# A change to a kernel

A Trainium2 kernel in raw Bass. Each change is traced through the code before it is run; then its result is given, and at the end why.

## The inputs

From the reference program:

~~~python
D_MODEL = 1024
BATCH = 1
SEQ = 512
DEPTH = 1
CHUNK = 64
QUERY_BLOCK = 2 * CHUNK
SB_HEADS = 8
SB_HEAD_DIM = 64
SB_WIDTH = SB_HEADS * SB_HEAD_DIM
CONV_GROUPS = 8
CONV_WIDTH = D_MODEL // 2
CONV_K = 3
N_BRANCHES = 2
IN_WIDTH = 3 * SB_WIDTH + 3 * CONV_WIDTH + N_BRANCHES * D_MODEL
PEER_HEADS = 8
PEER_QUERY_DIM = 256
PEER_HALF = PEER_QUERY_DIM // 2
N_KEYS = 128
N_EXPERTS = N_KEYS * N_KEYS
PEER_TOPK = 16
PEER_TOKEN_BLOCK = 128
RMS_EPS = 1e-6
kernel_name = 'hybrid_stickbreak_shortconv_peer'
_drawn_inputs = setup_inputs
def setup_inputs(seed: int = 0) -> dict:
    key = jax.random.key(seed)
    ks = jax.random.split(key, 16)
    f32 = jnp.float32
    nrm = lambda k, shape, s: jax.random.normal(k, shape, f32) * s
    return {
        'x': nrm(ks[0], (BATCH, SEQ, D_MODEL), 1.0),
        'norm_mix': 1.0 + nrm(ks[1], (DEPTH, D_MODEL), 0.02),
        'w_in': nrm(ks[2], (DEPTH, D_MODEL, IN_WIDTH), D_MODEL ** -0.5),
        'conv_w': nrm(ks[3], (DEPTH, CONV_K, 1, CONV_WIDTH), CONV_K ** -0.5),
        'conv_b': nrm(ks[4], (DEPTH, CONV_WIDTH), 0.01),
        'w_branch_a': nrm(ks[5], (DEPTH, SB_WIDTH, D_MODEL), SB_WIDTH ** -0.5),
        'w_branch_b': nrm(ks[6], (DEPTH, CONV_WIDTH, D_MODEL), CONV_WIDTH ** -0.5),
        'w_out': nrm(ks[7], (DEPTH, D_MODEL, D_MODEL), D_MODEL ** -0.5),
        'norm_ffn': 1.0 + nrm(ks[8], (DEPTH, D_MODEL), 0.02),
        'w_q': nrm(ks[9], (DEPTH, D_MODEL, PEER_HEADS * PEER_QUERY_DIM), D_MODEL ** -0.5),
        'sub_keys': nrm(ks[10], (DEPTH, PEER_HEADS, 2, N_KEYS, PEER_HALF), PEER_HALF ** -0.5),
        'expert_u': nrm(ks[11], (DEPTH, N_EXPERTS, D_MODEL), D_MODEL ** -0.5),
        'expert_v': nrm(ks[12], (DEPTH, N_EXPERTS, D_MODEL), PEER_HEADS ** -0.5),
        'final_norm': 1.0 + nrm(ks[13], (D_MODEL,), 0.02),
    }
def setup_inputs(seed=0):
    import zlib
    import numpy as np
    out = dict(_drawn_inputs(seed))
    spreads = {}
    factors = {'conv_b': 4.98, 'final_norm': 7.535, 'norm_ffn': 2.675}
    for name, (base, spread) in spreads.items():
        noise = np.random.default_rng([zlib.crc32(name.encode()), seed]).standard_normal(out[name].shape)
        drawn = base * np.exp(spread * noise) if base else spread * noise
        out[name] = __import__('jax').numpy.asarray(drawn.astype(out[name].dtype))
    for name, factor in factors.items():
        out[name] = (out[name] * factor).astype(out[name].dtype)
    return out
~~~

## The kernel

This version passes the check below. Parts that the changes do not touch are left out, as marked.

~~~python
from contextlib import ExitStack
import numpy as np
import concourse.bass as bass
from concourse import mybir
F = mybir.dt.float32
R = mybir.dt.float32r
U32 = mybir.dt.uint32
ALU = mybir.AluOpType
ACT = mybir.ActivationFunctionType
X = mybir.AxisListType.X
ds = bass.ds
P = 128
T = 512
D = 1024
NB = T // P
C = D // P
SBW = 512
CW = 512
HEADS = 8
PAIRS = HEADS // 2
HD = 64
CT = CW // P
KEYS = 128
LISTS = 16
TOPK = 16
EPS = 1e-6
NEG = -3.0e38
FAR = -1.0e30
NEWTON = -0.5
KB = 1024
PRIMED = 1
AHEAD = 4
# ... lines 33 to 36 left out
ROW = {0: 0, 1: 512, 3: 896, 2: 1024}
ZW = 1280
DB = NB - 1
DT = DB * P
SPARSE = NB - 1
SLOTS = HEADS * TOPK
STEPS = KEYS
RING, RING_D = 5, 7
class Map:
    def __init__(self, nc, base):
        self.nc, self.base = nc, base
    def put(self, name, kb, shape, dt=F):
        return self.nc.alloc_sbuf_tensor_at(name, shape, dt, offset=self.base + int(kb * KB))
def mix_program(nc, sem, psum, m, a, acc, sT, const, u_raw, u_in, u_view, ut_full, score, rank, gain, st):
# ... lines 51 to 93 left out
    SCORE_AT = ({0: (zt[0], 0), 1: (zt[1], 0), 3: (zt[1], 3 * P), 2: (zt[2], 0)},
                {0: (pj[2], 0), 1: (tp, 0), 3: (tp, 3 * P), 2: (pj[1], 0)})
    S = {n: sem(n) for n in (
# ... lines 97 to 114 left out
    def mix_sync(sp_):
# ... lines 116 to 119 left out
        def load(slot, r, src):
            sp_.wait_ge(S["consts"], 1)
            sp_.wait_ge(w_lo[slot], r + PRIMED)
            n = src.shape[1]
            sp_.dma_start(raw[slot][:, 0:n, :], src).then_inc(raw_in[slot], 16)
# ... lines 125 to 145 left out
        for i in range(3):
            sp_.dma_start(u_raw[i][:].unsqueeze(1), u_view[:, i:i + 1, :]).then_inc(u_in[i], 16)
    def mix_gpsimd(pool):
        nc.gpsimd.memset(ones[:], 1.0)
        nc.gpsimd.memset(zeros[:], 0.0)
        nc.gpsimd.iota(count[:], pattern=[[1, P]], base=0, channel_multiplier=0).then_inc(S["made"], 1)
        pool.wait_ge(S["made"], 1)
        nc.gpsimd.tensor_copy(iota[:], count[:])
        for out_, in_, op, fill, step, per in (
# ... lines 155 to 160 left out
        last.then_inc(S["consts"], 1)
        pool.wait_ge(S["consts"], 1)
        nc.gpsimd.tensor_copy(tri_r[:], tri[:])
        nc.gpsimd.tensor_copy(ones_r[:], ones[:]).then_inc(S["sum_consts"], 1)
        def split(slot, r):
            pool.wait_ge(w_hi[slot], r + 1)
            nc.gpsimd.tensor_tensor(wl[slot][:], raw[slot][:], wh[slot][:].bitcast(F),
                                    ALU.subtract).then_inc(w_lo[slot], 1)
# ... lines 169 to 177 left out
    def mix_tensor(pe):
        def chunk(out, slot, hi, lo, i, at, first, last):
            for n, (w, x) in enumerate(((wh, hi), (wh, lo), (wl, hi))):
                done = nc.tensor.matmul(out, w[slot][:, at, :], x[:, i, :],
                                        start=(first and n == 0), stop=(last and n == 2))
            return done
        def three_pass(out, slot, hi, lo, chunks, w0=0):
            for i in range(chunks):
                last = chunk(out, slot, hi, lo, i, w0 + i, i == 0, i == chunks - 1)
            return last
        def project(slot, r, hi, lo):
            pe.wait_ge(w_lo[slot], r + 1 + PRIMED)
            pe.wait_ge(taken[slot], r)
            three_pass(pj[slot][:], slot, hi, lo, C).then_inc(tile_done[slot], 1)
        def norm_transposes(c, blocks):
            for b in blocks:
                last = nc.tensor.transpose(nb_ring[c % len(nb_ring)][:, b * P:(b + 1) * P],
                                           xn[:, b, c * P:(c + 1) * P], ident[:])
            if b == NB - 1:
                last.then_inc(S["xT_full"], 1)
        def norm_project(first, r, parts):
# ... lines 199 to 207 left out
            for c in range(C):
                for n, x in enumerate((xh, xl)):
                    pe.wait_ge(S[("xT_hi", "xT_lo")[n]], first + c + 1)
                    nc.tensor.matmul(pj[0][:], wh[0][:, c, :], x[:, c, :], start=(c == 0 and n == 0), stop=False)
                if c == 0:
                    ready, more, blocks = parts[-1]
# ... lines 214 to 234 left out
        def sums(p, e):
            pe.wait_ge(S["sp_lo"], p * 2 + e + 1)
            pe.wait_ge(S["z_copied"], p * 2 + 2)
            pe.wait_ge(S["t_used"], p * 2 + e + PRIMED)
            for kb, o in ROW.items():
                for jb in range(kb, NB):
                    for half in (sph, spl):
                        last = nc.tensor.matmul(
                            zt[o // T][:, o % T + (jb - kb) * P:o % T + T - kb * P], (tri_r if jb == kb else ones_r)[:],
                            half[:, e, ROW[jb]:ROW[jb] + T - jb * P], start=(jb == kb and half is sph),
                            stop=(jb == NB - 1 and half is spl))
            last.then_inc(S["t_full"], 1)
        def outputs(p):
            pe.wait_ge(S["av_lo"], p + PRIMED)
            pe.wait_ge(S["v_ready"], p + 1)
            pe.wait_ge(S["att_ready"], p * 2 + 2)
            for kb in range(NB):
                for e in range(2):
                    h = slice(e * HD, (e + 1) * HD)
                    last = nc.tensor.matmul(av[h, kb * P:], v[:, kb, h], z[:, e, ROW[kb]:ROW[kb] + T - kb * P],
                                            start=(kb == 0), stop=(kb == NB - 1))
            last.then_inc(S["av_full"], 1)
        def transpose_v(p):
            pe.wait_ge(taken[2], p * 2 + 1)
            for b in range(NB):
                last = nc.tensor.transpose(tp[:, b * P:(b + 1) * P], vT[:, b * P:(b + 1) * P], ident[:])
            last.then_inc(S["vT_full"], 1)
# ... lines 262 to 266 left out
        def pair(p, r, before=None):
# ... lines 268 to 286 left out
        def gated(r, before=None):
# ... lines 288 to 309 left out
        def transpose_keys(g):
            for q in range(4):
                last = nc.tensor.transpose(zt[1 + g % 2][:, q * P:(q + 1) * P], key[:, 4 * g + q, :], ident[:])
            last.then_inc(S["key_T"], 1)
        def transpose_out(slot, i):
            pe.wait_ge(taken[slot], i + (L4 + 1))
            pe.wait_ge(S["x_added"], i * 2 + slot + PRIMED)
            for b in range(NB):
                last = nc.tensor.transpose(tp[:, b * P:(b + 1) * P], ot[slot][:, b * P:(b + 1) * P], ident[:])
            last.then_inc(S["oT_full"], 1)
# ... lines 320 to 342 left out
        def score_list(slot, i):
            pe.wait_ge(taken[slot], i + (L4 + C // 2 + 1))
            pe.wait_ge(S["s_out"], i * 2 + PRIMED)
            at = slice(i * 2 + slot, i * 2 + slot + 1) if isinstance(i, int) else ds(i * 2 + slot, 1)
            for b in range(NB):
                last = nc.tensor.matmul(zt[slot][:, b * P:(b + 1) * P], ot[slot][:, b * P:(b + 1) * P],
                                        keyT[:, at, :], start=True, stop=True)
            last.then_inc(S["s_full"], 1)
# ... lines 351 to 365 left out
        def norm_hi(first, gain):
            for c in range(C):
                act.wait_ge(S["xT_full"], first + c + 1)
                nc.scalar.activation(xh[:, c, :], nb_ring[c % 4][:], ACT.Copy,
                                     scale=vecs[:, gain + c:gain + c + 1]).then_inc(S["xT_hi"], 1)
        def copy_scores(p, e):
            act.wait_ge(S["z_full"], p + 1)
            for b, n in enumerate((T, T, ZW - 2 * T)):
                bank, at = SCORE_AT[e][(0, 1, 2)[b]]
                last = nc.scalar.activation(z[:, e, b * T:b * T + n], bank[:, at:at + n], ACT.Copy)
            last.then_inc(S["z_copied"], 1)
        def softplus(p, e):
            act.wait_ge(S["abs_done"], p * 2 + e + 1)
            nc.scalar.activation(sp[:, e, :], sp[:, e, :], ACT.Exp, scale=-1.0).then_inc(S["soft_done"], 1)
            act.wait_ge(S["soft_done"], p * 4 + 2 * e + 1)
            nc.scalar.activation(sp[:, e, :], sp[:, e, :], ACT.Ln, bias=1.0).then_inc(S["soft_done"], 1)
        def softplus_hi(p, e):
            act.wait_ge(S["sp_ready"], p * 2 + e + 1)
            nc.scalar.activation(sph[:, e, :], sp[:, e, :], ACT.Copy).then_inc(S["sp_hi"], 1)
        def exps(p, e):
            act.wait_ge(S["arg_ready"], p * 2 + e + 1)
            nc.scalar.activation(z[:, e, :], z[:, e, :], ACT.Exp).then_inc(S["att_ready"], 1)
        def attention_hi(p):
            act.wait_ge(S["av_full"], p + 1)
            nc.scalar.activation(ath[:, ds(p, 1), :] if not isinstance(p, int) else ath[:, p:p + 1, :],
                                 av[:], ACT.Copy).then_inc(S["av_hi"], 1)
        def take(slot, r, out, func=ACT.Copy, scale=1.0):
            act.wait_ge(tile_done[slot], r + 1)
            nc.scalar.activation(out, pj[slot][:], func, scale=scale).then_inc(taken[slot], 1)
        def high(slot, r):
            act.wait_ge(raw_in[slot], r * 16 + 16)
            act.wait_ge(tile_done[slot], r)
            nc.scalar.activation(wh[slot][:], raw[slot][:], ACT.Copy).then_inc(w_hi[slot], 1)
        def both_highs(c):
            act.wait_ge(S["raw_b"], c * 16 + 16)
            high(2, c + (PAIRS + CT))
# ... lines 402 to 420 left out
        def conv_hi(t):
            at = slice(t, t + 1) if isinstance(t, int) else ds(t, 1)
            act.wait_ge(S["cv_y"], t + 1)
            nc.scalar.activation(cvh[:, at, :], cy[:].unsqueeze(1), ACT.Copy).then_inc(S["cv_hi"], 1)
        def pair(p, r, before=None):
# ... lines 426 to 452 left out
        def gated(r, c, before=None):
# ... lines 454 to 472 left out
        gated(R0, 0, before=PAIRS - 1)
        with act.Fori(R0 + 1, L4) as r:
            gated(r, r - R0)
        def take_keys(g):
            act.wait_ge(S["key_T"], g + 1)
            nc.scalar.activation(keyT[:, 4 * g:4 * g + 4, :], zt[1 + g % 2][:], ACT.Copy).then_inc(S["key_ready"], 1)
# ... lines 479 to 503 left out
        def take_query(i, slot):
            act.wait_ge(S["s_full"], i * 2 + PRIMED)
            take(slot, i + (L4 + C // 2), ot[slot][:])
        def copy_list(i, slot):
            act.wait_ge(S["s_full"], i * 2 + (slot + 1 + PRIMED))
            at = slice(i * 2 + slot, i * 2 + slot + 1) if isinstance(i, int) else ds(i * 2 + slot, 1)
            nc.scalar.activation(score[:, :, at, :], zt[slot][:].rearrange("p (b o k) -> p b o k", b=NB, o=1),
                                 ACT.Copy).then_inc(S["s_out"], 1)
# ... lines 512 to 527 left out
        def last_list():
            take_query(L6 + 1, 1)
            copy_list(L6 + 1, 0)
            copy_list(L6 + 1, 1)
        return last_list
    def mix_vector(dve):
        done = [0]
        def chain(ins):
            done[0] += 1
            ins.then_inc(S["vchain"], 1)
            dve.wait_ge(S["vchain"], done[0])
        def scales(nth, blocks):
            va, r, t = (x[:, blocks] for x in (var, rs, tmp))
            nc.vector.tensor_scalar(va, ss[:, 0, blocks], 1.0 / D, EPS, ALU.mult, ALU.add).then_inc(S["var_ready"], 1)
            dve.wait_ge(S["root_ready"], nth)
            chain(nc.vector.reciprocal(r, r))
            chain(nc.vector.tensor_tensor(t, r, r, ALU.mult))
            chain(nc.vector.tensor_tensor(t, t, va, ALU.mult))
            nc.vector.scalar_tensor_tensor(r, t, -3.0, r, ALU.add, ALU.mult).then_inc(S["scales"], 1)
            dve.wait_ge(S["scales"], nth)
        def scaled(b, columns):
            nc.vector.tensor_scalar(xn[:, b, columns], acc[:, b, columns], rs[:, b:b + 1], None,
                                    ALU.mult).then_inc(S["xn_ready"], 1)
        def squares(half, blocks, columns):
            for b in blocks:
                nc.vector.scalar_tensor_tensor(scrap[:, b, columns], acc[:, b, columns], 1.0, acc[:, b, columns], ALU.mult,
                                               ALU.mult, accum_out=ss[:, half, b:b + 1]).then_inc(S["sq_done"], 1)
        def norm_lo(first, gain):
            for c in range(C):
                dve.wait_ge(S["xT_hi"], first + c + 1)
                nc.vector.scalar_tensor_tensor(xl[:, c, :], nb_ring[c % 4][:], vecs[:, gain + c:gain + c + 1],
                                               xh[:, c, :].bitcast(F), ALU.mult,
                                               ALU.subtract).then_inc(S["xT_lo"], 1)
# ... lines 561 to 576 left out
        def take_v(p):
            dve.wait_ge(S["vT_full"], p + 1)
            nc.vector.tensor_copy(v[:], tp[:].rearrange("p (b f) -> p b f", b=NB)).then_inc(S["v_ready"], 1)
        def diagonals(x, e):
            return (x[:, e, 0:2 * T].rearrange("p (b q) -> p b q", b=2)[:, :, 0:P],
                    x[:, e, ROW[3]:ROW[3] + 2 * P].rearrange("p (b q) -> p b q", b=2))
        def wide(mask):
            return mask[:].unsqueeze(1).broadcast_to([P, 2, P])
        def magnitudes(p, e):
            dve.wait_ge(S["z_copied"], p * 2 + e + 1)
            nc.vector.scalar_tensor_tensor(sp[:, e, :], z[:, e, :], -1.0, z[:, e, :], ALU.mult,
                                           ALU.max).then_inc(S["abs_done"], 1)
        def soft(p, e):
            dve.wait_ge(S["soft_done"], p * 4 + 2 * e + 2)
            nc.vector.scalar_tensor_tensor(sp[:, e, :], z[:, e, :], 0.0, sp[:, e, :], ALU.max,
                                           ALU.add).then_inc(S["vmax"], 1)
            dve.wait_ge(S["vmax"], p * 2 + e + 1)
            for part in diagonals(sp, e):
                last = nc.vector.tensor_tensor(part, part, wide(causal), ALU.mult)
            last.then_inc(S["sp_ready"], 1)
        def soft_lo(p, e):
            dve.wait_ge(S["sp_hi"], p * 2 + e + 1)
            nc.vector.tensor_tensor(spl[:, e, :], sp[:, e, :], sph[:, e, :].bitcast(F), ALU.subtract).then_inc(S["sp_lo"], 1)
        def arguments(p):
            for e in range(2):
                dve.wait_ge(S["t_full"], p * 2 + e + 1)
                for b, n in enumerate((T, T, ZW - 2 * T)):
                    last = nc.vector.tensor_tensor(z[:, e, b * T:b * T + n], z[:, e, b * T:b * T + n],
                                                   zt[b][:, 0:n], ALU.subtract)
                last.then_inc(S["t_used"], 1)
                dve.wait_ge(S["t_used"], p * 2 + e + 1 + PRIMED)
                for part in diagonals(z, e):
                    last = nc.vector.scalar_tensor_tensor(part, part, 0.0, wide(gap), ALU.min, ALU.add)
                last.then_inc(S["arg_ready"], 1)
        def attention_lo(p):
            dve.wait_ge(S["av_hi"], p + 1)
            at = slice(p, p + 1) if isinstance(p, int) else ds(p, 1)
            nc.vector.tensor_tensor(atl[:, at, :], av[:].unsqueeze(1), ath[:, at, :].bitcast(F),
                                    ALU.subtract).then_inc(S["av_lo"], 1)
        wcol = m.put("wcol", 198.5, [P, 4])
        def convolve(t):
            def step(n, ins):
                ins.then_inc(S["conv"], 1)
                dve.wait_ge(S["conv"], t * 3 + n)
# ... lines 621 to 635 left out
        def pair(p, before=None):
            if before is not None:
                arguments(before)
                attention_lo(before)
            magnitudes(p, 0)
            take_v(p)
            soft(p, 0)
            magnitudes(p, 1)
            soft_lo(p, 0)
            soft(p, 1)
            soft_lo(p, 1)
            convolve(p)
# ... lines 648 to 662 left out
        def add_out(c):
            dve.wait_ge(S["oT_full"], c + 1 + PRIMED)
            part = acc[:, :, slice(c * P, c * P + P) if isinstance(c, int) else ds(c * P, P)]
            nc.vector.tensor_tensor(part, part, tp[:].rearrange("p (b f) -> p b f", b=NB),
                                    ALU.add).then_inc(S["x_added"], 1)
# ... lines 668 to 685 left out
        for h in range(HEADS - 1):
            dve.wait_ge(S["s_out"], h * 2 + 2 + PRIMED)
            for k in range(12 if h < HEADS - 2 else AHEAD):
                rank(dve, h, k)
    programs = {"sync": mix_sync, "gpsimd": mix_gpsimd, "tensor": mix_tensor, "scalar": mix_scalar, "vector": mix_vector}
    return programs, S["s_out"], tile_done[0], L4 + C // 2 + LISTS // 2
def rank_stage(nc, sem, m, score):
# ... lines 693 to 700 left out
    EACH = 33
    best8, rest8 = slice(0, 8), slice(8, 16)
    flat_c, flat_l = (t[:].rearrange("p u x y -> p u (x y)") for t in (cand, cleft))
    def rank(dve, g, k):
# ... lines 705 to 714 left out
        if k == 0:
            for i, q, row, _ in parts:
                v.max(top[:, i, q, best8], row).then_inc(ranked, 1)
        elif k == 1:
            dve.wait_ge(ranked, n0 + 4)
            for i, q, row, place in parts:
                v.max_index(place[:, best8], top[:, i, q, best8], row).then_inc(ranked, 1)
        elif k == 2:
            for i, q, row, _ in parts:
                v.match_replace(left[:, i, q, :], top[:, i, q, best8], row, NEG).then_inc(ranked, 1)
        elif k == 3:
            dve.wait_ge(ranked, n0 + 12)
            for i, q, _, _ in parts:
                v.max(top[:, i, q, rest8], left[:, i, q, :]).then_inc(ranked, 1)
        elif k == 4:
            dve.wait_ge(ranked, n0 + 16)
            for i, q, _, place in parts:
                v.max_index(place[:, rest8], top[:, i, q, rest8], left[:, i, q, :]).then_inc(ranked, 1)
        elif k == 5:
            v.tensor_tensor(cand[:], top[:, :, 0, :].unsqueeze(3).broadcast_to([P, 2, TOPK, TOPK]),
                            top[:, :, 1, :].unsqueeze(2).broadcast_to([P, 2, TOPK, TOPK]), ALU.add).then_inc(ranked, 1)
        elif k == 6:
            dve.wait_ge(ranked, n0 + 21)
            for i in range(2):
                v.max(bests[i][:, best8], flat_c[:, i, :]).then_inc(ranked, 1)
        elif k == 7:
            dve.wait_ge(ranked, n0 + 23)
            for i in range(2):
                v.match_replace(flat_l[:, i, :], bests[i][:, best8], flat_c[:, i, :], NEG).then_inc(ranked, 1)
        elif k == 8:
            for i in range(2):
                v.max_index(pos[:, i, best8], bests[i][:, best8], flat_c[:, i, :]).then_inc(ranked, 1)
        elif k == 9:
            dve.wait_ge(ranked, n0 + 25)
            for i in range(2):
                v.max(bests[i][:, rest8], flat_l[:, i, :]).then_inc(ranked, 1)
        elif k == 10:
            dve.wait_ge(ranked, n0 + 29)
            for i in range(2):
                v.max_index(pos[:, i, rest8], bests[i][:, rest8], flat_l[:, i, :]).then_inc(ranked, 1)
        elif k == 11:
            dve.wait_ge(ranked, n0 + 31)
            v.tensor_single_scalar(both_picks[:, :, 0, :], pos[:], 4, ALU.logical_shift_right).then_inc(ranked, 1)
# ... lines 758 to 760 left out
ROUNDS = KEYS // G4 // 2
FIRST, EVERY = 12, 36
EACH_BLOCK = P // 8
BATCHES = DT // 8
def hot_step(k):
    return FIRST + EVERY * (k // EACH_BLOCK) + 2 * (k % EACH_BLOCK) + 2
HOT = {hot_step(k): k for k in range(BATCHES)}
SPREAD = {hot_step(k) + 2 + h: 2 * k + h for k in range(BATCHES) for h in range(2)}
GATHER = {hot_step(k) + 3 + h: 2 * k + h for k in range(BATCHES) for h in range(2)}
SEND = {hot_step(4 * q + 3) + 4: q for q in range(BATCHES // 4)}
AHEAD_AT = (12, 13, 14, 15, 19, 20, 22, 23)
KEYED = {SPARSE: (4, 5, 6, 7), 0: (8, 9, 10, 11)}
RANKED = (AHEAD, 9, 14, 19, 24)
GATED_IN = {5: (SPARSE, 0)}
EXPS = {8: (SPARSE, 0)}
GATED_OUT = {10: SPARSE, 11: 0}
# ... lines 777 to 782 left out
KEY_STEP = {n: (b, p) for b, steps in KEYED.items() for p, n in enumerate(steps)}
IN_UP = 120
def rows_of(n):
# ... lines 786 to 790 left out
    if n == FIRST + 3:
        return 1
    if FIRST + 2 <= n < FIRST + 2 + EVERY + 24 and t < 24:
        return t % 4 // 3
    if n > FIRST + EVERY * 2 and (n % 16 == 15 or n > 117 and n % 2):
        return 1
    return 2
def rows_done(n):
    if n < 128:
        return min(IN_UP, sum(rows_of(i) for i in range(n + 1)))
    z = n - 127
    return IN_UP + 4 * z if z <= 2 else SLOTS + (z - 2) * SLOTS // (2 * ROUNDS - 3)
def ring_plan():
    plan, users = [], {}
    for x in range(2 * SLOTS):
        k = x % RING if x < SLOTS else (x - SLOTS) % RING_D
        before = users.setdefault(k, [])
        plan.append((k, before[-1] + 1 if before else 0, len(before) + 1))
        before.append(x)
    return plan
PLAN = ring_plan()
def experts_program(nc, sem, psum, m, a, acc, sT, const, score, rank_of, gain, st, hd, gd, raw, u_in, u_view, ut_full, shared, out):
# ... lines 813 to 829 left out
    acc3 = acc[:, SPARSE, :].rearrange("p (c f) -> p c f", c=C)
    index = m.put("index", 111, [P, SLOTS], U32)
    weight = m.put("weight", 111.5, [P, SLOTS])
    dots = m.put("dots", 186, [P, SLOTS])
    gate3 = m.put("gate3", 186.5, [P, SLOTS])
    ring = [m.put(f"ring{i}", kb, [P, D]) for i, kb in enumerate((187.75, 191.75, 195.75, 199.75, 203.75, 104, 180))]
    v_raw = [m.put(f"v_raw{i}", 52 + 16 * i, [P, G4, D]) for i in range(2)]
    vh = [m.put(f"vh{i}", kb, [P, G4, D], R) for i, kb in enumerate((112, 84))]
    vl = [m.put(f"vl{i}", kb, [P, G4, D], R) for i, kb in enumerate((128, 16))]
    dh = [m.put(f"dh{i}", kb, [P, G4, DT]) for i, kb in enumerate((144, 168))]
    dg = [m.put(f"dg{i}", kb, [P, DT // 32, G4, 32]) for i, kb in enumerate((150, 174))]
    wh = [m.put(f"dwh{i}", kb, [P, G4, DT], R) for i, kb in enumerate((156, 32))]
    wl = [m.put(f"dwl{i}", kb, [P, G4, DT], R) for i, kb in enumerate((162, 38))]
# ... lines 843 to 855 left out
    S = {n: sem(n) for n in (
# ... lines 857 to 859 left out
    row_in = [sem(f"row_in{i}") for i in range(RING_D)]
    v_in, dg_in, dh_in, v_hi, v_lo, w_f, w_hi, w_lo, mm_done = (
        [sem(f"d_{n}{i}") for i in range(2)] for n in ("v_in", "g_in", "h_in", "v_hi", "v_lo", "w_f", "w_hi", "w_lo", "mm_done"))
    Z = {n: sem("d_" + n) for n in "fn_in fn_neg sum_full sq root vchain scales normed half out var added".split()}
    hv = hd.rearrange("i (r s) t -> i r s t", s=2)
# ... lines 865 to 868 left out
    HALF = STEPS // 2
    ORDER = {SPARSE: 0, 0: 1, 1: 2, 2: 3}
    def experts_sync(sp_):
# ... lines 872 to 875 left out
        def load(r, buffers=range(4)):
            for s in buffers:
                sp_.wait_ge(ut_full[s % 2], r * 2 + s // 2)
                sp_.dma_start(raw[s][:].unsqueeze(1), uv[:, ds(r, 1), s, :]).then_inc(u_in[s], 16)
        def load_rows(s, at):
            sp_.dma_start(v_raw[s][:].rearrange("p j d -> p (j d)").unsqueeze(1), vv[:, at, :]).then_inc(v_in[s], 16)
        def load_part(s, j):
            sp_.dma_start(v_raw[s][:, j:j + 1, :], vv[:, s:s + 1, j * D:(j + 1) * D]).then_inc(v_part[s], 16)
        def send(q):
            sp_.wait_ge(S["g_sum"], 8 * q + 8 + PRIMED)
            sp_.dma_start(gd[:, :, :].rearrange("b p x -> p b x")[:, q:q + 1, :],
                          grid[:].rearrange("p j n -> p (j n)").unsqueeze(1)).then_inc(S["g_out"], 16)
        def load_acts(s, at):
            sp_.dma_start(dh[s][:].rearrange("p j t -> p (j t)").unsqueeze(1), hg[:, at, :]).then_inc(dh_in[s], 16)
        def load_gates(s, at):
            sp_.dma_start(dg[s][:].rearrange("p b j n -> p b (j n)"),
                          gv[:, :, at, :].rearrange("p b o x -> p b (o x)")).then_inc(dg_in[s], 16)
        sp_.wait_ge(last_tile, tiles)
        load(0, range(3, 4))
        for r in range(1, STEPS // 4):
            load(r, range(2))
            if 4 * r - 4 in SEND:
                send(SEND[4 * r - 4])
            load(r, range(2, 4))
            if r in AHEAD_AT:
                i = AHEAD_AT.index(r)
                if i in (0, G4):
                    sp_.wait_ge(ranked, EACH * (12 + i))
                elif i == G4 + 2:
                    sp_.wait_ge(S["selT_full"], DB)
                load_part(*divmod(i, G4))
# ... lines 907 to 913 left out
        for s in range(2):
            sp_.wait_ge(h_out[s], (HALF + PRIMED) * 16)
        with sp_.Fori(1, ROUNDS) as r:
            for s in range(2):
                sp_.wait_ge(w_lo[s], r + PRIMED)
# ... lines 919 to 921 left out
                load_rows(s, ds(r * 2 + s, 1))
        sp_.wait_ge(S["row_used"], SLOTS)
        sp_.dma_start(fnorm[:], a["final_norm"].unsqueeze(0).broadcast_to([P, D])).then_inc(Z["fn_in"], 16)
        for n, b in enumerate((SPARSE, *range(DB - 1))):
# ... lines 926 to 930 left out
    def experts_tensor(pe):
        def transposes(n, q=0):
            s = n % 2
            pe.wait_ge(u_in[n % 4], q * 16 + (n // 4 * 16 + 16))
            pe.wait_ge(ut_lo[s], q * 2 + n // 2)
            for c in range(C):
                last = nc.tensor.transpose(utp[s][:, c * P:(c + 1) * P], raw[n % 4][:, c * P:(c + 1) * P], ident[:])
            last.then_inc(ut_full[s], 1)
        def products(n, q=0):
            s = n % 2
            pe.wait_ge(ut_lo[s], q * 2 + (n // 2 + 1))
            pe.wait_ge(h_done[s], q * 2 + (n // 2 + PRIMED))
            for c in range(C):
                for i, (w, x) in enumerate(((uh, xh), (uh, xl), (ul, xh))):
                    last = nc.tensor.matmul(zb[s][:, 0:DT], w[s][:, c, :], x[:, c, 0:DT],
                                            start=(c == 0 and i == 0), stop=(c == C - 1 and i == 2))
            last.then_inc(u_mm[s], 1)
        def step(n, q=0):
            transposes(n + 1, q)
            products(n, q)
        def turn(b):
            pe.wait_ge(S["sel_ready"], b + 1)
            pe.wait_ge(S["g_evac"], b * (P // 4) + PRIMED)
            for n, bank in enumerate((gp[:, 0:P], gp[:, P:2 * P], gp[:, T:T + P])):
                last = nc.tensor.transpose(bank, sel[:, ORDER[b] % 2, n, :], ident[:])
            last.then_inc(S["selT_full"], 1)
        def spread(x, q=0):
            s, half = x // 2 % 2, x % 2
            if half == 0:
                pe.wait_ge(hot_ready[s], q + (x // 4 + 1))
                pe.wait_ge(hot_hi[s], q + (x // 4 + 1))
                pe.wait_ge(hot_lo[s], q + (x // 4 + 1))
            pe.wait_ge(S["g_evac"], q * 4 + (x + PRIMED))
            for n in range(4):
                at = 4 * half + n
                last = nc.tensor.matmul(gp[:, n * 2 * P:(n + 1) * 2 * P], hot[s][:, at, 0, :],
                                        hot[s][:, at, 1:3, :].rearrange("p g k -> p (g k)"), start=True, stop=True)
            last.then_inc(g_full[s], 1)
# ... lines 969 to 971 left out
        for b in range(DB):
# ... lines 973 to 977 left out
            with pe.Fori(0, 8) as q:
                for n in range(4):
                    step(n0 + 4 + n, q)
                    spread(32 * b + n, q)
        for n in range(FIRST + EVERY * DB, STEPS - 1):
            step(n)
        products(STEPS - 1)
        def down(s, r, first=False, final=False):
            pe.wait_ge(v_lo[s], r + 1 + PRIMED)
            pe.wait_ge(w_lo[s], r + 1 + PRIMED)
            for k in range(2 * DB):
                b, half = k // 2, k % 2
                if first and k >= 4:
                    pe.wait_ge(h_done[5 - k], HALF + PRIMED)
                for j in range(G4):
                    for n, (w, v) in enumerate(((wh, vh), (wh, vl), (wl, vh))):
                        last = nc.tensor.matmul(sums[k], w[s][:, j, b * P:(b + 1) * P],
                                                v[s][:, j, half * T:(half + 1) * T],
                                                start=(first and j == 0 and n == 0),
                                                stop=(final and j == G4 - 1 and n == 2))
                if final:
                    last.then_inc(Z["sum_full"], 1)
# ... lines 1000 to 1003 left out
        down(1, 0)
        with pe.Fori(1, ROUNDS - 1) as r:
            for s in range(2):
                down(s, r)
        down(0, ROUNDS - 1)
        down(1, ROUNDS - 1, final=True)
    def experts_scalar(act, last_list):
        def high(n):
            s, r = n % 2, n // 2
            act.wait_ge(ut_full[s], r + 1 + PRIMED)
            act.wait_ge(u_mm[s], r + PRIMED)
            nc.scalar.activation(uh[s][:].rearrange("p c f -> p (c f)"), utp[s], ACT.Copy).then_inc(ut_hi[s], 1)
        def gelu(n):
            s, r = n % 2, n // 2
            act.wait_ge(u_mm[s], r + 1 + PRIMED)
            act.wait_ge(h_out[s], r * 16 + PRIMED * 16)
            nc.scalar.activation(hb[s][:], zb[s][:, 0:DT], ACT.Gelu).then_inc(h_done[s], 1)
            act.wait_ge(h_done[s], r + 1 + PRIMED)
            act.dma_start(hv[:, r:r + 1, s, :], hb[s][:].unsqueeze(1)).then_inc(h_out[s], 16)
        def exps(*blocks):
            nc.scalar.preload_act_table_set("exp_and_others")
            for b in blocks:
                gates = sel[:, ORDER[b] % 2, 2, :]
                act.wait_ge(S["exp_in"], ORDER[b] + 1)
                nc.scalar.activation(gates, gates, ACT.Exp).then_inc(S["exp_out"], 1)
            nc.scalar.preload_act_table_set("gelu_and_others")
        def keep(b):
            act.wait_ge(S["selT_full"], b + 1)
            nc.scalar.activation(selT[:, :, b * P:(b + 1) * P], gp[:, 0:2 * P].rearrange("p (q t) -> p q t", q=2),
                                 ACT.Copy).then_inc(S["selT_in"], 1)
        def hi(k):
            s = k % 2
            act.wait_ge(S["hot_eq"], k + 1)
            for n in range(8):
                t = 8 * k + n
                last = nc.scalar.activation(hot[s][:, n, 1, :], hot[s][:, n, 2, :].bitcast(F), ACT.Copy,
                                            scale=gate_hi[:, t:t + 1].bitcast(F))
            last.then_inc(hot_hi[s], 1)
        def evac(x):
            k, half = x // 2, x % 2
            act.wait_ge(g_full[k % 2], k // 2 * 2 + half + 1 + PRIMED)
            if x >= 2:
                act.wait_ge(S["g_sum"], x - 1 + PRIMED)
            nc.scalar.activation(parts[half][:].rearrange("p n g k -> p (n g k)"), gp, ACT.Copy).then_inc(S["g_evac"], 1)
        def rows_hi(s, r):
            if isinstance(r, int) and r == 0:
                act.wait_ge(v_part[s], G4 * 16)
            else:
                act.wait_ge(v_in[s], r * 16)
            nc.scalar.activation(vh[s][:], v_raw[s][:], ACT.Copy).then_inc(v_hi[s], 1)
        def first_rows_hi(half, done):
            at = slice(2 * half, 2 * half + 2)
            act.wait_ge(v_part[0], G4 * 16)
            nc.scalar.activation(vh[0][:, at, :], v_raw[0][:, at, :], ACT.Copy).then_inc(done, 1)
        def weights_hi(s, r):
            act.wait_ge(w_f[s], r + 1)
            nc.scalar.activation(wh[s][:], dh[s][:], ACT.Copy).then_inc(w_hi[s], 1)
        high(0)
        last_list()
        for n in range(STEPS):
            if n + 1 < STEPS:
                high(n + 1)
            if n in HOT:
# ... lines 1067 to 1072 left out
            if n - FIRST in range(0, EVERY * DB, EVERY):
                keep((n - FIRST) // EVERY)
            if n == STEPS - 4:
                act.wait_ge(S["g_out"], (DT // 32 + PRIMED) * 16)
                first_rows_hi(0, S["v_half"])
            if n == STEPS - 3:
                first_rows_hi(1, v_hi[0])
            if n == STEPS - 2:
                act.wait_ge(ut_full[0], HALF - 1 + PRIMED)
                act.wait_ge(S["x3_ready"], 1)
# ... lines 1083 to 1085 left out
        weights_hi(1, 0)
        for r in range(1, ROUNDS):
            for s in range(2):
                act.wait_ge(mm_done[s], r)
                rows_hi(s, r)
                weights_hi(s, r)
                if 2 * r + s == 3:
                    act.wait_ge(S["row_used"], SLOTS)
                    nc.scalar.activation(dots[:], dots[:], ACT.Gelu).then_inc(S["dot_act"], 1)
        def square(b, half):
            nc.scalar.activation(psum[:, 6 * T + half * T:7 * T + half * T], acc[:, b, half * T:(half + 1) * T], ACT.Square,
                                 accum_out=ss[:, half, b:b + 1]).then_inc(Z["sq"], 1)
        def root(n, b):
            act.wait_ge(Z["var"], n + 1)
            nc.scalar.activation(rs[:, b:b + 1], var[:, b:b + 1], ACT.Sqrt).then_inc(Z["root"], 1)
        nc.scalar.preload_act_table_set("sqrt_and_others")
        act.wait_ge(S["row_used"], 2 * SLOTS)
        square(SPARSE, 0)
        square(SPARSE, 1)
        root(0, SPARSE)
        for b in range(DB):
            for half in range(2):
                act.wait_ge(Z["added"], 2 * b + half + 1)
                square(b, half)
            root(b + 1, b)
        act.wait_ge(Z["scales"], NB)
        nc.scalar.activation(acc[:, DB - 1, 0:T], last_block[:, 0:T], ACT.Copy, scale=rs[:, DB - 1:DB]).then_inc(Z["half"], 1)
        act.wait_ge(Z["half"], 1)
        act.dma_start(out[0, (DB - 1) * P:DB * P, 0:T], acc[:, DB - 1, 0:T]).then_inc(Z["out"], 16)
    def experts_gpsimd(pool):
        tables = a["expert_u"][0], a["expert_v"][0]
        def fetch(x):
            k, used, _ = PLAN[x]
            if used:
                pool.wait_ge(S["row_used"], used)
            if k == 5:
                pool.wait_ge(ut_full[1], HALF + PRIMED)
            nc.gpsimd.indirect_dma_start(
                out=ring[k][:], out_offset=None, in_=tables[x // SLOTS],
                in_offset=bass.IndirectOffsetOnAxis(ap=index[:, x % SLOTS:x % SLOTS + 1], axis=0),
            ).then_inc(row_in[k], 16)
        def lo(k):
            s = k % 2
            pool.wait_ge(hot_hi[s], k // 2 + 1)
            low_ = hot[s][:, :, 2, :]
            nc.gpsimd.tensor_tensor(low_, low_.bitcast(F), gate_lo[:, 8 * k:8 * k + 8].unsqueeze(2).broadcast_to([P, 8, KEYS]),
                                    ALU.mult).then_inc(hot_lo[s], 1)
        def gather(x):
            n0 = x % 8 * 4
            pool.wait_ge(S["g_evac"], x + 1 + PRIMED)
            if x % 8 == 0 and x:
                pool.wait_ge(S["g_out"], (x // 8 + PRIMED) * 16)
            nc.gpsimd.tensor_tensor(grid[:, :, n0:n0 + 4].rearrange("p k n -> p n k"), parts[x % 2][:, :, 0, :],
                                    parts[x % 2][:, :, 1, :], ALU.add).then_inc(S["g_sum"], 1)
        for n in range(STEPS):
            if n == 8:
                pool.wait_ge(S["index_ready"], 1)
                for x in range(RING):
                    fetch(x)
            elif n > 8:
                for x in range(RING + rows_done(n - 2), RING + rows_done(n - 1)):
                    fetch(x)
            if n in GATHER:
                gather(GATHER[n])
            if n in HOT:
                lo(HOT[n])
        for x in range(RING + rows_done(126), 2 * SLOTS):
            fetch(x)
    def experts_vector(dve):
        def low(n):
            s, r = n % 2, n // 2
            dve.wait_ge(ut_hi[s], r + 1)
            nc.vector.tensor_tensor(ul[s][:].rearrange("p c f -> p (c f)"), utp[s],
                                    uh[s][:].rearrange("p c f -> p (c f)").bitcast(F), ALU.subtract).then_inc(ut_lo[s], 1)
        def keys(b, p):
            half, q, nth = slice(p // 2 * 4, p // 2 * 4 + 4), p % 2, ORDER[b] * 4 + p
            of = picks[:, 0 if b == SPARSE or b == 1 else 1, half, :, :]
            view = eq[:].rearrange("p (h k) x -> p h k x", h=HEADS // 2)
            all_ = [P, HEADS // 2, TOPK, TOPK]
            if p == 0:
                dve.wait_ge(ranked, EACH * {SPARSE: 8, 0: 8, 1: 12, 2: 16}[b])
            if nth:
                dve.wait_ge(S["found"], nth)
            nc.vector.tensor_tensor(view, of[:, :, q, :].unsqueeze(3).broadcast_to(all_),
                                    iota[:, 0:TOPK].unsqueeze(1).unsqueeze(1).broadcast_to(all_),
                                    ALU.is_equal).then_inc(S["eq_hot"], 1)
            dve.wait_ge(S["eq_hot"], nth + 1)
            nc.vector.tensor_tensor(view, view, of[:, :, 2 + q, :].unsqueeze(2).broadcast_to(all_),
                                    ALU.mult).then_inc(S["eq_key"], 1)
            dve.wait_ge(S["eq_key"], nth + 1)
            nc.vector.tensor_reduce(sel[:, ORDER[b] % 2, q, p // 2 * 64:p // 2 * 64 + 64], eq[:], X,
                                    ALU.add).then_inc(S["found"], 1)
        def address():
            dve.wait_ge(S["found"], 4)
            nc.vector.scalar_tensor_tensor(index[:], sel[:, 0, 0, :], float(KEYS), sel[:, 0, 1, :], ALU.mult,
                                           ALU.add).then_inc(S["index_ready"], 1)
        def gate_in(b):
            gates = sel[:, ORDER[b] % 2, 2, :].rearrange("p (h k) -> p h k", h=HEADS)
            of = best[:, 0 if b == SPARSE or b == 1 else 1]
            nc.vector.tensor_tensor(gates, of, of[:, :, 0:1].broadcast_to([P, HEADS, TOPK]), ALU.subtract).then_inc(S["exp_in"], 1)
        def gate_out(b):
            n = ORDER[b]
            gates = sel[:, n % 2, 2, :].rearrange("p (h k) -> p h k", h=HEADS)
            dve.wait_ge(S["exp_out"], n + 1)
            nc.vector.tensor_reduce(total[:, 0, :], gates, X, ALU.add).then_inc(S["gate_norm"], 1)
            dve.wait_ge(S["gate_norm"], 2 * n + 1)
            nc.vector.reciprocal(total[:, 1, :], total[:, 0, :]).then_inc(S["gate_norm"], 1)
            dve.wait_ge(S["gate_norm"], 2 * n + 2)
# ... lines 1194 to 1199 left out
                scaled.then_inc(S["weighed"], 1)
        def split_gates(b):
            cols = slice(b * P, (b + 1) * P)
            dve.wait_ge(S["selT_full"], b + 1)
            nc.vector.tensor_copy(gate_hi[:, cols], gp[:, T:T + P]).then_inc(S["gate_split"], 1)
            dve.wait_ge(S["gate_split"], 2 * b + 1)
            nc.vector.tensor_tensor(gate_lo[:, cols], gp[:, T:T + P], gate_hi[:, cols].bitcast(F), ALU.subtract).then_inc(S["gate_split"], 1)
            dve.wait_ge(S["gate_split"], 2 * b + 2)
            dve.wait_ge(S["selT_in"], b + 1)
        def one_hots(k):
            s, cols = k % 2, slice(8 * k, 8 * k + 8)
            keys_ = iota[:].unsqueeze(1).broadcast_to([P, 8, KEYS])
            dve.wait_ge(g_full[s], k // 2 * 2 + PRIMED)
            nc.vector.tensor_tensor(hot[s][:, :, 2, :], selT[:, 1, cols].unsqueeze(2).broadcast_to([P, 8, KEYS]), keys_,
                                    ALU.is_equal).then_inc(S["hot_eq"], 1)
            nc.vector.tensor_tensor(hot[s][:, :, 0, :], selT[:, 0, cols].unsqueeze(2).broadcast_to([P, 8, KEYS]), keys_,
                                    ALU.is_equal).then_inc(hot_ready[s], 1)
        def row(x):
            slot, _, uses = PLAN[x]
            at = ring[slot][:].rearrange("p (c f) -> p c f", c=C)
            k = x % SLOTS
            dve.wait_ge(row_in[slot], uses * 16)
            if x < SLOTS:
                nc.vector.scalar_tensor_tensor(at, at, 1.0, x3 if x < IN_UP else x3_late[:], ALU.mult, ALU.mult,
                                               accum_out=dots[:, k:k + 1]).then_inc(S["row_used"], 1)
            else:
                if x > SLOTS:
                    dve.wait_ge(S["row_used"], x)
                nc.vector.scalar_tensor_tensor(acc3, at, weight[:, k:k + 1], acc3, ALU.mult, ALU.add).then_inc(S["row_used"], 1)
        def rows_lo(s, r):
            dve.wait_ge(v_hi[s], r + 1)
            nc.vector.tensor_tensor(vl[s][:], v_raw[s][:], vh[s][:].bitcast(F), ALU.subtract).then_inc(v_lo[s], 1)
        def first_rows_lo(half, ready):
            at = slice(2 * half, 2 * half + 2)
            dve.wait_ge(ready, 1)
            return nc.vector.tensor_tensor(vl[0][:, at, :], v_raw[0][:, at, :], vh[0][:, at, :].bitcast(F), ALU.subtract)
        def weights_lo(s, r):
            dve.wait_ge(w_hi[s], r + 1)
            nc.vector.tensor_tensor(wl[s][:], dh[s][:], wh[s][:].bitcast(F), ALU.subtract).then_inc(w_lo[s], 1)
        def weights(s, r):
            dve.wait_ge(dh_in[s], r * 16 + 16)
            dve.wait_ge(dg_in[s], r * 16 + 16)
            w = dh[s][:].rearrange("p j (b n) -> p j b n", n=32)
            nc.vector.tensor_tensor(w, w, dg[s][:].rearrange("p b j n -> p j b n"), ALU.mult).then_inc(w_f[s], 1)
        for n in range(STEPS):
            low(n)
            if n < 4:
                if n == 0:
                    dve.wait_ge(scores_out, LISTS + PRIMED)
                for k in range(RANKED[n], RANKED[n + 1]):
                    rank(dve, HEADS - 2 + k // 12, k % 12)
            elif n == 4:
                nc.vector.scalar_tensor_tensor(x3, acc3, st[:, 3, SPARSE:SPARSE + 1], gain[:].rearrange("p (c f) -> p c f", c=C),
                                               ALU.mult, ALU.mult).then_inc(S["x3_ready"], 1)
            for b in (1, 2):
                t = n - (FIRST + EVERY * b - 34)
                if 0 <= t < 24:
                    for i in range(2 * t - 2, 2 * t + 2) if t % 2 else ():
                        rank(dve, 4 + 4 * b + i // 12, i % 12)
            if n in KEY_STEP:
                keys(*KEY_STEP[n])
            for b in GATED_IN.get(n, ()):
                gate_in(b)
            if n == KEYED[SPARSE][3]:
                dve.wait_ge(S["x3_ready"], 1)
                address()
            if n in GATED_OUT:
                gate_out(GATED_OUT[n])
            if n - FIRST - 1 in range(0, EVERY * DB, EVERY):
                split_gates((n - FIRST - 1) // EVERY)
            if n in HOT:
                one_hots(HOT[n])
            for x in range(rows_done(n - 1), rows_done(n)):
                row(x)
            if n == STEPS - 3:
                first_rows_lo(0, S["v_half"])
            elif n == STEPS - 2:
                weights(0, 0)
            elif n == STEPS - 1:
                first_rows_lo(1, v_hi[0]).then_inc(v_lo[0], 1)
        weights_lo(0, 0)
        dve.wait_ge(S["x3_ready"], 2)
        for z in range(1, 2 * ROUNDS):
            weights(z % 2, z // 2)
            rows_lo(z % 2, z // 2)
            weights_lo(z % 2, z // 2)
            if z == 3:
                dve.wait_ge(S["dot_act"], 1)
                dve.wait_ge(S["weighed"], 1)
                nc.vector.tensor_tensor(weight[:], dots[:], gate3[:], ALU.mult).then_inc(S["weighed"], 1)
                dve.wait_ge(S["weighed"], 2)
            for x in range(rows_done(127 + z - 1), rows_done(127 + z)):
                row(x)
        for x in range(rows_done(127 + 2 * ROUNDS - 1), 2 * SLOTS):
            row(x)
        done = [0]
        def chain(ins):
            done[0] += 1
            ins.then_inc(Z["vchain"], 1)
            dve.wait_ge(Z["vchain"], done[0])
        def add(k):
            b, half = k // 2, k % 2
            dve.wait_ge(Z["sum_full"], k + 1)
            part = acc[:, b, half * T:(half + 1) * T]
            nc.vector.tensor_tensor(part, part, sums[k], ALU.add).then_inc(Z["added"], 1)
        def scale(n, b):
            va, r, t = (x[:, b:b + 1] for x in (var, rs, tmp))
            dve.wait_ge(Z["sq"], 2 * n + 2)
            nc.vector.scalar_tensor_tensor(va, ss[:, 0, b:b + 1], D * EPS, ss[:, 1, b:b + 1], ALU.add,
                                           ALU.add).then_inc(Z["var"], 1)
            dve.wait_ge(Z["root"], n + 1)
            chain(nc.vector.reciprocal(r, r))
            chain(nc.vector.scalar_tensor_tensor(t, va, r, r, ALU.mult, ALU.mult))
            nc.vector.scalar_tensor_tensor(r, t, -3.0, r, ALU.add, ALU.mult).then_inc(Z["scales"], 1)
            dve.wait_ge(Z["scales"], n + 1)
        def norm_out(n, b):
            scale(n, b)
            nc.vector.scalar_tensor_tensor(acc[:, b, :], acc[:, b, :], rs[:, b:b + 1], fnorm[:], ALU.mult,
                                           ALU.mult).then_inc(Z["normed"], 1)
        def weigh(half):
            at, b = slice(half * T, (half + 1) * T), DB - 1
            dve.wait_ge(Z["added"], 2 * b + half + 1)
            chain(nc.vector.tensor_tensor(last_block[:, at], acc[:, b, at], fnorm[:, at], ALU.mult))
# ... lines 1323 to 1335 left out
        nc.vector.tensor_single_scalar(acc[:, DB - 1, T:D], last_block[:, T:D], rs[:, DB - 1:DB], ALU.mult).then_inc(Z["normed"], 1)
    return {"sync": experts_sync, "gpsimd": experts_gpsimd, "tensor": experts_tensor, "scalar": experts_scalar,
            "vector": experts_vector}
def layer(nc, a, out):
    ctx = ExitStack()
    with ctx:
        def sem(name):
            return ctx.enter_context(nc.semaphore(name))
        psum = ctx.enter_context(nc.psum_tensor("psum", [P, 8 * T], F))
# ... lines 1345 to 1354 left out
        hd = nc.dram_tensor("expert_act", (P, KEYS, DT), F).ap()
        gd = nc.dram_tensor("expert_gate", (DT // 32, P, KEYS * 32), F).ap()
# ... lines 1357 to 1364 left out
        with nc.Block() as block:
            @block.sync
            def _(sp_):
                mix["sync"](sp_)
                experts["sync"](sp_)
            @block.gpsimd
            def _(pool):
                mix["gpsimd"](pool)
                experts["gpsimd"](pool)
            @block.tensor
            def _(pe):
                mix["tensor"](pe)
                experts["tensor"](pe)
            @block.scalar
            def _(act):
                last_list = mix["scalar"](act)
                experts["scalar"](act, last_list)
            @block.vector
            def _(dve):
                mix["vector"](dve)
                experts["vector"](dve)
_INS = ["x", "norm_mix", "w_in", "conv_w", "conv_b", "w_branch_a", "w_branch_b", "w_out", "norm_ffn", "w_q",
        "sub_keys", "expert_u", "expert_v", "final_norm"]
def kernel(**inputs):
# ... lines 1389 to 1392 left out
    for name in _INS:
        x = np.ascontiguousarray(inputs[name])
        arrays[f"in_{name}"] = x
        a[name] = nc.dram_tensor(f"in_{name}", x.shape, mybir.dt.from_np(x.dtype), kind="ExternalInput").ap()
    out = nc.dram_tensor("out_0", (1, T, D), F, kind="ExternalOutput").ap()
# ... lines 1398 to 1401 left out
~~~

## The check

Each version is built for the chip and then run in the instruction-level simulator with its race detector on. The run must end, and the outputs must be finite and agree with the reference within bounds. A version can fail by a data race, a semaphore race, a deadlock, NaN or inf, wrong values, a read of memory that it has not written, or a refusal by the build. The simulator fills memory that was never written with NaN and refuses most reads of bytes that still belong to an earlier tile.

## Change 1, to the kernel above

~~~diff
--- before.py
+++ after.py
@@ -1124,6 +1124,11 @@
                 out=ring[k][:], out_offset=None, in_=tables[x // SLOTS],
                 in_offset=bass.IndirectOffsetOnAxis(ap=index[:, x % SLOTS:x % SLOTS + 1], axis=0),
             ).then_inc(row_in[k], 16)
+        def weights(s, r):
+            pool.wait_ge(dh_in[s], r * 16 + 16)
+            pool.wait_ge(dg_in[s], r * 16 + 16)
+            w = dh[s][:].rearrange("p j (b n) -> p j b n", n=32)
+            nc.gpsimd.tensor_tensor(w, w, dg[s][:].rearrange("p b j n -> p j b n"), ALU.mult).then_inc(w_f[s], 1)
         def lo(k):
             s = k % 2
             pool.wait_ge(hot_hi[s], k // 2 + 1)
@@ -1149,8 +1154,15 @@
                 gather(GATHER[n])
             if n in HOT:
                 lo(HOT[n])
-        for x in range(RING + rows_done(126), 2 * SLOTS):
+        x = RING + rows_done(126)
+        for z in range(2 * ROUNDS):
+            weights(z % 2, z // 2)
+            while x < 2 * SLOTS and PLAN[x][1] <= rows_done(127 + z):
+                fetch(x)
+                x += 1
+        while x < 2 * SLOTS:
             fetch(x)
+            x += 1
     def experts_vector(dve):
         def low(n):
             s, r = n % 2, n // 2
@@ -1236,11 +1248,6 @@
         def weights_lo(s, r):
             dve.wait_ge(w_hi[s], r + 1)
             nc.vector.tensor_tensor(wl[s][:], dh[s][:], wh[s][:].bitcast(F), ALU.subtract).then_inc(w_lo[s], 1)
-        def weights(s, r):
-            dve.wait_ge(dh_in[s], r * 16 + 16)
-            dve.wait_ge(dg_in[s], r * 16 + 16)
-            w = dh[s][:].rearrange("p j (b n) -> p j b n", n=32)
-            nc.vector.tensor_tensor(w, w, dg[s][:].rearrange("p b j n -> p j b n"), ALU.mult).then_inc(w_f[s], 1)
         for n in range(STEPS):
             low(n)
             if n < 4:
@@ -1273,14 +1280,11 @@
                 row(x)
             if n == STEPS - 3:
                 first_rows_lo(0, S["v_half"])
-            elif n == STEPS - 2:
-                weights(0, 0)
             elif n == STEPS - 1:
                 first_rows_lo(1, v_hi[0]).then_inc(v_lo[0], 1)
         weights_lo(0, 0)
         dve.wait_ge(S["x3_ready"], 2)
         for z in range(1, 2 * ROUNDS):
-            weights(z % 2, z // 2)
             rows_lo(z % 2, z // 2)
             weights_lo(z % 2, z // 2)
             if z == 3:
~~~

### Trace

1. The diff, hunk by hunk.
 - Pool gains `weights(s, r)`: waits on `dh_in[s]` and `dg_in[s]`, multiplies `dh[s]` in place by `dg[s]`, increments `w_f[s]`.
 - The tail of `experts_gpsimd`: one loop of fetches becomes 2*ROUNDS stages, each `weights(z % 2, z // 2)` then the fetches with `PLAN[x][1] <= rows_done(127 + z)`, then a clean-up loop.
 - `experts_vector` loses the definition of `weights`.
 - It also loses the call `weights(0, 0)` at n = STEPS-2 and the call in the z loop, and with them the Vector waits on `dh_in` and `dg_in`.

2. Operands and names. `dh`, `dg`, `dh_in`, `dg_in`, `w_f` belong to `experts_program`, so the closure sees them. `dh[s]` is [P, G4, DT]; the 6 KB from `dh[0]` at 144 to `dg[0]` at 150 fits G4 = 4, DT = 384 in fp32. The view `p j (b n) -> p j b n` gives [128, 4, 12, 32]; `dg` is [128, 12, 4, 32] and its rearrangement `p b j n -> p j b n` has the same shape. Both lie in SBUF, so the PSUM ban the Trainium skill states for GpSimd is not touched. fp32 ALU.mult on Pool is already used in `lo`. Three free dimensions keep the partition in dim 0. Input and output are the same bytes element for element, and each Q7 core works on its own 16 partitions, so in-place use is sound.

3. Can Pool read `dh` before the load, or overwrite a read? `pool.wait_ge(dh_in[s], r * 16 + 16)` and the matching `dg_in` wait demand 16 on the first trip, 32 on the second, 256 at r = 15. Each semaphore takes 16 per load, and the loop on sync waits `w_lo[s]` at r + PRIMED before the next load into that slot, so only one load per slot is in flight. Full counts mean landed data.

4. Consumers of the product. ACT: `act.wait_ge(w_f[s], r + 1)` then reads `dh[s]` into `wh[s]`, then increments `w_hi[s]`. Vector: `weights_lo` waits `w_hi[s]` at r + 1 and reads `dh[s]`. Vector no longer wrote those bytes itself; is it still ordered behind the multiply? Pool's completion feeds `w_f`, ACT's copy follows it, and `w_hi` follows the copy, so the chain covers it. Reloads of `dh` and `dg` wait for `w_lo`, which follows `w_hi`, which follows Pool's reading of `dg`. No overwrite escapes.

5. Increments of `w_f[s]`. Vector's only increment site is removed and Pool's is added: for s = 0 at z = 0, 2, ..., 30 and for s = 1 at z = 1, ..., 31, sixteen each, in order. A single producer with values 1 to 16; ACT's calls shown use the same r. No second engine can meet the wait.

6. Waits removed from Vector: what else did they guard? At n = 126 the removed call preceded `first_rows_lo(1, v_hi[0])` at n = 127. That reads the result of ACT's `first_rows_hi` and waits `v_hi[0]`; ACT had already waited `g_out` at its full count. `weights_lo(0, 0)` has its `w_hi` wait. In the z loop, `rows_lo(1, 0)` writes `vl[1]` at 16 KB and used to come behind `dh_in[1]`; now it comes behind `weights_lo(0, 0)`, `x3_ready` at 2 and `v_hi[1]` at 1. What held 16 to 32 KB before is left out, as are the ACT lines that call `rows_hi(1, 0)` and the sync lines 907 to 913. The printed part shows that ACT's `high` and the `STEPS - 2` block wait on PE progress, and that `v_hi[1]` is a data dependency of `rows_lo`; nothing printed makes the removed wait the sole guard. For later z, `rows_lo` waits `v_hi[s]`, which ACT issues only after `mm_done[s]` reaches r, covering reuse of `vl[s]` by PE. This remains the weakest spot, without a fault shown.

7. Deadlock: stage 0. ROUNDS = 128/4/2 = 16. Before the stages, Pool has issued fetches up to RING + rows_done(126) - 1, which is at least as far as Vector's rows at n = 127 need, since a step does at most 2 rows and RING is 5. Vector rows reach rows_done(127), at most 120. Pool's last loop fetches have `used = x - 4`, at most rows_done(126), which Vector reaches at n = 126 with no `w_f` needed. `weights(0, 0)` needs the gate load, which needs `g_out` and so `g_sum`; Pool's gathers were all issued earlier. Nothing in that chain needs the remaining fetches.

8. Stages by number. rows_done(128) = 124, rows_done(129) = 128, rows_done(130) = 128 + 128//29 = 132, rows_done(158) = 256. PLAN: x = 125 needs 121, 126 needs 122, 127 needs 123; 128 (slot 0, last user 125) needs 126, 129 needs 127, 130 needs 128, 131 needs 124, 132 needs 125, 133 and 134 need 0, 135 needs 129.
 - z = 0: limit 120, so nothing beyond x = 124.
 - z = 1: limit 124, x = 125, 126, 127; 128 stops it. Vector's stage 1 rows are 120 to 123, already fetched.
 - z = 2: limit 128, x = 128 to 134. Vector rows 124 to 127 are already fetched.
 - z = 3: limit 132, x = 135 to 138; Vector rows 128 to 131 were fetched at z = 2.
 - z = 31: limit 256, the rest goes out; the clean-up loop finds little or nothing.

9. Can a stage wait on a later one? A fetch in stage z waits for a row count that Vector reaches no later than its own stage z. Vector's stage z needs `weights_lo(z)`, hence `weights(z)`, which Pool issues before those fetches. Conversely row x needs fetch x; always `PLAN[x][1] <= x`, so every fetch up to x is admitted by stage z when x < rows_done(127 + z). Inside the stage, fetch x waits only on rows below x. No cycle. `k == 5` waits `ut_full[1]` at HALF + PRIMED, which PE's last transposes supply without Pool's stages.

10. The z = 3 coupling: ACT, after `weights_hi(1, 1)`, waits `row_used` at 128. Vector reaches 128 in stage 2, from fetches of stage 1. Pool's `weights(3)` follows stage 2 fetches, whose largest wait is 128. Vector then waits `dot_act`, and proceeds. Sync's reload for z waits `w_lo` from z - 2, which is already behind. This closes too.

11. New neighbours on Pool: indirect DMAs read `index` and write `ring`; `ring[5]` is 104 to 108, `ring[6]` 180 to 184, while `dh` and `dg` occupy 144 to 156 and 168 to 180. No overlap, and the fetch waits are unchanged in order.

12. Weighing. The product has the same values, a complete semaphore chain and no wait cycle on Pool. The riskiest new access is Pool's in-place write of `dh[s]`, closed in front by `pool.wait_ge(dh_in[s], r * 16 + 16)` and behind by `act.wait_ge(w_f[s], r + 1)`. The residue is `rows_lo(1, 0)` losing an earlier wait near unseen lines. The forecast is that the version passes.

Verdict before the run: it passes the check (chance of passing: 82 in 100).

### Result

The version passed the check. It also gave the right result on a Trainium2 chip.

## Why change 1 passed

A near version deadlocked:

~~~text
DeadlockException: Deadlock detected!
simulate(): machine quiescent with 48 timeline(s) still parked — deadlock:
  core 0 I-10021: parked on SemWait { wait: SyncWait { sync_type: semaphore, id: 237, ant_name: Some("d_w_lo0"), wait_mode: sem_ge_reg, wait_value: None, wait_reg: Some("SP_tmp_637") }, receive_overhead_ns: 0 }
  core 0 I-1566: parked on SemWait { wait: SyncWait { sync_type: semaphore, id: 211, ant_name: Some("row_used"), wait_mode: sem_ge_imm, wait_value: Some(126), wait_reg: None }, receive_overhead_ns: 8 }
[cut]
~~~

From that version to this one:

~~~diff
--- before.py
+++ after.py
@@ -1155,11 +1155,13 @@
             if n in HOT:
                 lo(HOT[n])
-        weights(0, 0)
-        for z in range(1, 2 * ROUNDS):
-            for x in range(RING + rows_done(127 + z - 2), RING + rows_done(127 + z - 1)):
+        x = RING + rows_done(126)
+        for z in range(2 * ROUNDS):
+            weights(z % 2, z // 2)
+            while x < 2 * SLOTS and PLAN[x][1] <= rows_done(127 + z):
                 fetch(x)
-            weights(z % 2, z // 2)
-        for x in range(RING + rows_done(127 + 2 * ROUNDS - 2), 2 * SLOTS):
+                x += 1
+        while x < 2 * SLOTS:
             fetch(x)
+            x += 1
     def experts_vector(dve):
         def low(n):
~~~

The fragile place is Pool's queue. It now carries both the multiply that releases each stage and fetches that wait for Vector's rows of that stage. The line that keeps it right is `while x < 2 * SLOTS and PLAN[x][1] <= rows_done(127 + z)`, placed after `weights(z % 2, z // 2)`. A fetch is issued only once every multiply that Vector needs to reach its `row_used` count has been issued.

The near version ran `range(RING + rows_done(127 + z - 2), RING + rows_done(127 + z - 1))` before `weights`. At z = 2 that is x = 125 to 128. `PLAN[128]` is slot 0, last used by x = 125, so `fetch(128)` waits for `row_used` at 126: the value in the message on I-1566.

Vector reaches only `rows_done(128)` = 124 in stage 1. Rows 124 to 127 come in stage 2, behind `weights_lo(0, 1)`, which needs the `weights(0, 1)` standing behind that fetch on Pool. Sync, parked on `d_w_lo0`, is likely held by the same missing `weights_lo`.

Here x = 128 is refused at z = 1 (126 > 124) and admitted at z = 2 (126 <= 128), after the multiply. The rule comes from the code: a wait must not stand ahead, on its own queue, of the work that satisfies it.

The trace in hindsight. The forecast was right. Steps 8 and 9 decided it: they list 128 as needing 126, stop it at z = 1 on the limit 124, and show that each fetch waits for a count Vector reaches no later than its own stage. Recounted, the argument holds; one line of step 8 is loose. The last fetches, x = 254 and 255, wait for 248 and 249 and are admitted at z = 30, where the limit is 128 + 28 * 128 // 29 = 251, so z = 31 and the clean-up loop issue none. The verdict does not rest on it.

Step 12 ranked the in-place write of `dh[s]` as the riskiest access; the near run shows the fetch order was the fragile one.

Step 3 rested on left-out lines for `load_acts` and `load_gates`, steps 5 and 6 for ACT's first calls, steps 7 and 8 for `rows_of`. The run with the race detector found no race around the removed Vector waits, so step 6's doubt is settled for the check; the one chip run gave the right result.

To carry over. When work moves onto an in-order queue that also issues waiting DMAs, compute for each fetch the count it waits for and the stage that produces it, and check that this stage's multiply is issued ahead of the fetch. Recount at the change of ring size, where a slot's last user shifts.
